# A change to a kernel

A Trainium2 kernel in raw Bass for eight cores. Each change is traced through the code before it is run; then its result is given, and at the end why.

## The inputs

From the reference program:

~~~python
D_MODEL = 1024
BATCH = 1
SEQ = 512
DEPTH = 1
MLA_HEADS = 8
MLA_NOPE = 64
MLA_ROPE = 32
MLA_V = 64
MLA_Q_RANK = 384
MLA_KV_RANK = 256
RET_HEADS = 4
RET_DK = 64
RET_DV = 128
RET_CHUNK = 128
FF_DIM = 2816
Q_BLOCK = 128
ROPE_BASE = 10000.0
NORM_EPS = 1e-6
GN_EPS = 1e-6
IN_SIZES = (MLA_Q_RANK, MLA_KV_RANK, MLA_ROPE,
            RET_HEADS * RET_DK, RET_HEADS * RET_DK, RET_HEADS * RET_DV, RET_HEADS * RET_DV,
            D_MODEL, D_MODEL)
IN_WIDTH = sum(IN_SIZES)
kernel_name = "hybrid_mla_retention_gated_macaron"
_drawn_inputs = setup_inputs
def setup_inputs(seed: int = 0) -> dict:
    key = jax.random.key(seed)
    ks = jax.random.split(key, 24)
    f32 = jnp.float32
    def w(k, shape, fan_in):
        return jax.random.normal(k, (DEPTH,) + shape, f32) * (fan_in ** -0.5)
    def gain(k, n):
        return 1.0 + 0.02 * jax.random.normal(k, (DEPTH, n), f32)
    return {
        "x": jax.random.normal(ks[0], (BATCH, SEQ, D_MODEL), f32),
        "positions": jnp.broadcast_to(jnp.arange(SEQ, dtype=jnp.int32), (BATCH, SEQ)),
        "ffn1_pre_w": gain(ks[1], D_MODEL),
        "ffn1_w1": w(ks[2], (D_MODEL, 2 * FF_DIM), D_MODEL),
        "ffn1_w2": w(ks[3], (FF_DIM, D_MODEL), FF_DIM),
        "ffn1_post_w": gain(ks[4], D_MODEL),
        "mix_pre_w": gain(ks[5], D_MODEL),
        "w_in": w(ks[6], (D_MODEL, IN_WIDTH), D_MODEL),
        "mla_q_norm_w": gain(ks[7], MLA_Q_RANK),
        "mla_w_uq": w(ks[8], (MLA_Q_RANK, MLA_HEADS * (MLA_NOPE + MLA_ROPE)), MLA_Q_RANK),
        "mla_kv_norm_w": gain(ks[9], MLA_KV_RANK),
        "mla_w_ukv": w(ks[10], (MLA_KV_RANK, MLA_HEADS * (MLA_NOPE + MLA_V)), MLA_KV_RANK),
        "ret_gn_w": gain(ks[11], RET_HEADS * RET_DV),
        "w_branch_mla": w(ks[12], (MLA_HEADS * MLA_V, D_MODEL), MLA_HEADS * MLA_V),
        "w_branch_ret": w(ks[13], (RET_HEADS * RET_DV, D_MODEL), RET_HEADS * RET_DV),
        "w_out": w(ks[14], (D_MODEL, D_MODEL), D_MODEL),
        "mix_post_w": gain(ks[15], D_MODEL),
        "ffn2_pre_w": gain(ks[16], D_MODEL),
        "ffn2_w1": w(ks[17], (D_MODEL, 2 * FF_DIM), D_MODEL),
        "ffn2_w2": w(ks[18], (FF_DIM, D_MODEL), FF_DIM),
        "ffn2_post_w": gain(ks[19], D_MODEL),
    }
def setup_inputs(seed=0):
    import zlib
    import numpy as np
    out = dict(_drawn_inputs(seed))
    spreads = {}
    factors = {'ffn1_post_w': 3.93,
     'mla_q_norm_w': 8.0,
     'mla_kv_norm_w': 8.0,
     'ret_gn_w': 32.568,
     'mix_post_w': 11.041,
     'ffn2_pre_w': 19.289,
     'ffn2_post_w': 34.744}
    for name, (base, spread) in spreads.items():
        noise = np.random.default_rng([zlib.crc32(name.encode()), seed]).standard_normal(out[name].shape)
        drawn = base * np.exp(spread * noise) if base else spread * noise
        out[name] = __import__('jax').numpy.asarray(drawn.astype(out[name].dtype))
    for name, factor in factors.items():
        out[name] = (out[name] * factor).astype(out[name].dtype)
    return out
~~~

## The kernel

This version passes the check below. Parts that the changes do not touch are left out, as marked.

~~~python
import math
import concourse.bass as bass
from concourse import mybir
F32 = mybir.dt.float32
F32R = mybir.dt.float32r
I32 = mybir.dt.int32
ACT = mybir.ActivationFunctionType
ALU = mybir.AluOpType
AX = mybir.AxisListType
CORES = 8
P = 128
D = 1024
KD = D // P
T = 512
TB = T // P
OWN = T // CORES
FF = 2816
NJ = FF // P
PART = [8, 7, 7]
PART0 = [0, 8, 15]
QR, KVR = 384, 256
NQ, NKV = QR // P, KVR // P
HEADS, NOPE, ROPE, DV = 8, 64, 32, 64
DQK = NOPE + ROPE
# ... lines 25 to 27 left out
MASKED = -1e30
HALF = D // 2
HP = HEADS // 2
# ... lines 31 to 37 stand in the diff
UF1 = 0
# ... lines 39 to 44 stand in the diff
                 ("uq", NQ, HEADS * P, 2), ("br", 4, D, 2), ("bm", 4, D, 2), ("wo", KD, D, 2)]
                + [(f"w1_{i}", KD, 4 * w, 1) for i, w in enumerate(W1_COLS)] + [("w2", NJ, D, 2)])
OWN_UNITS = [(name, k0, min(step, rows - k0), width) for name, rows, width, step in OWN_PRODUCTS
# ... lines 48 to 58 left out
SLOT_OF = [INPUT_SLOTS[n - OWN_UNIT0["uq"]] if u[0] == "uq" else
# ... lines 60 to 62 left out
PRE1, POST1, PREM, CKV = 0, 1, 3, 5
SPLIT = {POST1: 1}
CHUNKS = [KD, KD, 1, KD, KD, NKV]
FIRST_HALF = (POST1, PREM)
SQ0 = [sum(CHUNKS[:n]) for n in range(len(CHUNKS) + 1)]
# ... lines 68 to 70 left out
for _name, _n in (("pre1", KD), ("post1", KD), ("prem", KD), ("qn", NQ), ("kvn", NKV), ("gn", RH),
                  ("pre2", KD), ("eps", 1), ("eps4", 1), ("freq_m", 1), ("sign_m", 1),
                  ("freq_r", 1), ("sign_r", 1), ("half_pi", 1)):
    COLS[_name] = _at
    _at += _n
NCOLS = _at
# ... lines 77 to 99 left out
def pi_parts(n):
    rest, out = 2 * math.pi, []
    for i in range(n):
        step = 2.0 ** (-9 - 12 * i)
        part = math.floor(rest / step) * step if i < n - 1 else rest
# ... lines 105 to 111 stand in the diff
    def place(name, shape, dt):
        size = (math.prod(shape[1:]) * 4 + 31) // 32 * 32
        top[0] += size
        return at(name, shape, dt, top[0] - size)
# ... lines 116 to 123 stand in the diff
    xl = place("xl", [P, KD, T], F32R)
    fo = at("fo", [P, KD, T], F32, xh_at)
    sq = [place(f"sq{s}", [P, T], F32) for s in range(2)]
    av = [place(f"av{s}", [P, T], F32) for s in range(2)]
    acc_at = top[0]
    acc = place("acc", [P, T], F32)
    rsb = place("rsb", [P, T], F32)
# ... lines 131 to 133 left out
    ones, ident, pair = cst[:, 0:P], cst[:, P:2 * P], cst[:, 2 * P:3 * P]
# ... lines 135 to 139 left out
    (rown, rhalf, qss, qrms, qrec, cqfac, mrms, mrec, hrms, hrec, fss, frms, frec) = [
        place(n, [P, 1], F32) for n in ("rown rhalf qss qrms qrec cqfac mrms mrec hrms hrec fss frms frec").split()]
# ... lines 142 to 149 stand in the diff
    turns_hi = at("turns_hi", [P, T], F32, u + 110592)
# ... lines 151 to 199 left out
    psum = nc.alloc_psum_tensor("psum", [P, 8, T], F32)
    COL, BC, SECOND = 6, 7, 3
    def g(name, i=0, rows=slice(0, P)):
        return gain[rows, COLS[name] + i:COLS[name] + i + 1]
    def gains(name, n):
        return gain[:, COLS[name]:COLS[name] + n]
    sems = ("blank_ready first0 first1 first_hi first_lo raw0 raw1 raw2 raw3 cols_landed cst_landed hi_ready "
            "lo_ready unit_used x0 x1 x2 x3 x4 x5 x6 x7 xh_ready xl_ready sq_ready acc_ready col_ready "
            "rms_ready rc_ready dg_ready bc_ready rsb_ready rscol_ready gs_ready silu_ready sgr_ready a_ready "
            "ah_ready al_ready f_copied fs_ready h_ready pos_landed preloaded half_done chain act_chain "
# ... lines 210 to 216 stand in the diff
        e.matmul(dst, lhs_hi, rhs_hi, start=start, stop=False, skip_group_check=True)
        e.matmul(dst, lhs_hi, rhs_lo, start=False, stop=False, skip_group_check=True)
        return e.matmul(dst, lhs_lo, rhs_hi, start=False, stop=stop, skip_group_check=True)
    def bank_free(e, name):
        before = READ[name] - READERS[name]
        if before:
            e.wait_ge(S[f"bank{BANK[name]}_read"], before)
    def made(e, name):
        e.wait_ge(S["made"], MADE[name])
    def frees(ins, name):
        ins.then_inc(S[f"bank{BANK[name]}_read"], 1)
    def was_read(e, name):
        e.wait_ge(S[f"bank{BANK[name]}_read"], READ[name])
    def of(name, rows=slice(0, P), cols=slice(0, T)):
        return psum[rows, BANK[name], cols]
    A, B = slice(0, OWN), slice(OWN, P)
# ... lines 233 to 239 stand in the diff
        cols = slice(UNIT // 2 * half, UNIT // 2 * (half + 1))
        e.dma_start(raw[n0][:, cols], src[:, cols]).then_inc(S[f"raw{n0}" if half else f"first{n0}"], 16)
    def split_hi_half(e, n0, half):
        cols = slice(UNIT // 2 * half, UNIT // 2 * (half + 1))
        e.wait_ge(S[f"raw{n0}" if half else f"first{n0}"], 16)
        e.activation(whi[n0][:, cols], raw[n0][:, cols], ACT.Copy).then_inc(S["hi_ready" if half else "first_hi"], 1)
    def split_lo_half(e, n0, half):
        cols = slice(UNIT // 2 * half, UNIT // 2 * (half + 1))
# ... lines 248 to 264 stand in the diff
        return whi[n0 % RING][:, P * k:P * k + P], wlo[n0 % RING][:, P * k:P * k + P]
# ... lines 266 to 272 left out
    def square(e, n, i, src, cols=slice(0, T)):
        slots = 4 if n in BY_HALVES else 2
        if i >= slots:
            e.wait_ge(S["acc_ready"], AC0[n] + i - slots + 1)
        elif n:
            e.wait_ge(S["col_ready"], n - 1 if n == PREM + 1 else n)
        if i == 2 and n == PREM:
            e.wait_ge(S["al_ready"], NJ)
        e.activation(square_at(n, i)[:, cols], src, ACT.Square).then_inc(S["sq_ready"], 1)
    def accumulate(e, n, i):
        if i == CHUNKS[n] - 1 and n in AS_IT_IS:
            return
        e.wait_ge(S["sq_ready"], SQ0[n] + i + 1)
        t = slice(0, T) if n == POST1 and i < KD - SPLIT[n] else tokens_of(n)
        src = square_at(n, i)[:, t]
        if i == 0 and n - 1 != POST1:
            if n:
                e.wait_ge(S["col_ready"], n - 1 if n == PREM + 1 else n)
            e.tensor_copy(acc[:, t], src).then_inc(S["acc_ready"], 1)
        else:
            e.wait_ge(S["acc_ready"], AC0[n] + i)
            e.tensor_tensor(acc[:, t], acc[:, t], src, ALU.add).then_inc(S["acc_ready"], 1)
# ... lines 295 to 330 left out
        elif n in (POST1, PREM + 1, CKV):
# ... lines 332 to 342 left out
    def keep_rs(e, n):
# ... lines 344 to 347 left out
        e.activation(rsb[:, t], psum[:, BC, t], ACT.Copy).then_inc(S["rsb_ready"], 1)
    PRE = ("pre1", "prem")
    def entered(s, half, k):
        return k + 1 if s == 0 else KD + KD * half + k + 1
    def enter_act(e, s, k, half=0):
        t = HALVES[half] if s else slice(0, T)
        if s == 0:
            if k == 0:
                e.wait_ge(S["cols_landed"], 16)
# ... lines 357 to 375 stand in the diff
    WARM_START = 28
    block = nc.Block()
    with block as block:
        @block.sync
        def _(sp):
            load_half(sp, wf1[0], 0, 0)
            sp.dma_start(gain[:], cols).then_inc(S["cols_landed"], 16)
            for k in range(KD):
                sp.dma_start(hres[:, k, :], x[:, k, :]).then_inc(S[f"x{k}"], 16)
# ... lines 385 to 389 left out
            load(sp, wf1[2], 2)
# ... lines 391 to 398 stand in the diff
                name, _, rows_in, width = OWN_UNITS[n]
                slot = SLOT_OF[n]
                if TURN_OF[n] > 1:
                    done, value = RELEASE[max(m for m in range(n) if SLOT_OF[m] == slot)]
                    sp.wait_ge(S[done], value)
                elif slot < EARLY_SLOTS:
                    sp.wait_ge(S["unit_used"], UM - 2 + (slot >= 2) + (slot >= 3))
                elif slot in INPUT_SLOTS:
                    sp.wait_ge(S["unit_used"], UNIT_OF["rv1"] + 1)
# ... lines 408 to 438 left out
        def _(pe):
            def first_units(s, n0, banks):
                for half in range(2 if s else 1):
                    t = HALVES[half] if s else slice(0, T)
                    lags = [LAG if s and half == 0 and c == 2 else 0 for c in range(len(banks))]
                    for step in range(KD + max(lags)):
                        if step < KD:
                            pe.wait_ge(S["xl_ready"], entered(s, half, step))
                        for c, dst in enumerate(banks):
# ... lines 448 to 451 left out
                                pe.wait_ge(S["first_lo"], n0 + c + 1)
# ... lines 453 to 459 stand in the diff
                            sum_columns(pe, (POST1 + 1, PREM)[half])
                        if s and step == CAST_AT[half]:
                            broadcast(pe, (POST1 + 1, PREM)[half])
            def unit8(n0, dst, ks=range(KD)):
                if ks[0] == 0:
# ... lines 465 to 471 stand in the diff
            for _ in range(WARM_START):
# ... lines 473 to 477 left out
            sum_columns(pe, PRE1)
# ... lines 479 to 501 stand in the diff
            for half in range(2):
                t = HALVES[half]
                pe.wait_ge(S["sq_ready"], SQ0[POST1] + KD - 2 + half)
                for j, (n, k, last) in enumerate(tiles_of):
                    if k == 0:
                        pe.wait_ge(S["lo_ready"], n + 1)
                    hi, lo = tile(n, k)
# ... lines 509 to 763 left out
        def _(act):
# ... lines 765 to 776 left out
            preload(act, ACT.Sqrt)
# ... lines 778 to 799 stand in the diff
            last_out(act, 0)
# ... lines 801 to 926 left out
            def gate(i):
                made(act, f"g{i}")
                act.wait_ge(S["h2_factor"], 1)
                if i >= 2:
                    was_read(act, f"u{i - 2}")
                w = slice(0, W1_COLS[i])
                frees(act.activation(silu2[:, i % 2, w], of(f"g{i}", cols=w), ACT.Silu, scale=hrec[:]), f"g{i}")
# ... lines 934 to 949 left out
        def _(dve):
# ... lines 951 to 955 left out
            def rotation_angle(t):
                if t == 0:
                    dve.wait_ge(S["pos_landed"], 16)
                    for i, name in enumerate(("freq_m", "freq_r")):
                        link(dve.tensor_scalar(angle[:, i, :], posi[:], g(name), None, ALU.mult))
                a = angle[:, t, :]
                magic = 1.5 * 2.0 ** 23
                link(dve.tensor_scalar(turns[:], a, 1 / (2 * math.pi), magic, ALU.mult, ALU.add))
                link(dve.tensor_scalar(turns[:], turns[:], magic, None, ALU.subtract))
                link(dve.tensor_scalar(turns_hi[:], turns[:], 1 / 4096.0, magic, ALU.mult, ALU.add))
                link(dve.tensor_scalar(turns_hi[:], turns_hi[:], magic, None, ALU.subtract))
                link(dve.scalar_tensor_tensor(out=turns[:], in0=turns_hi[:], scalar=-4096.0, in1=turns[:],
                                              op0=ALU.mult, op1=ALU.add))
                for part in pi_parts(4):
                    for src, f in ((turns_hi, 4096.0), (turns, 1.0)):
                        link(dve.scalar_tensor_tensor(out=a, in0=src[:], scalar=-part * f, in1=a,
                                                      op0=ALU.mult, op1=ALU.add))
                link(dve.tensor_scalar(a, a, 3.1415925, -3.1415925, ALU.min, ALU.max))
# ... lines 974 to 981 left out
            for k in range(KD):
                accumulate(dve, PRE1, k)
                if k in SPLIT_AT:
# ... lines 985 to 1011 stand in the diff
                t = HALVES[half]
                for k in range(KD + 2):
                    if k < KD:
                        if k == 0:
                            dve.wait_ge(S["bc_ready"], POST1 + half + 1)
                        dve.tensor_tensor(fo[:, k, t], fo[:, k, t], psum[:, (BC, SECOND)[half], t],
                                          ALU.mult).then_inc(S["fs_ready"], 1)
# ... lines 1019 to 1024 stand in the diff
                        accumulate(dve, POST1 + 1, 0)
# ... lines 1026 to 1171 left out
                dve.tensor_tensor(mg[:, part], tm[:, part], tr[:, part], ALU.add).then_inc(S["merged"], 1)
# ... lines 1173 to 1215 left out
            dve.wait_ge(S["h2_ready"], 2)
            for i in range(2):
                part = slice(QUARTER * i, QUARTER * (i + 1))
                dve.scalar_tensor_tensor(out=fin[:, part], in0=mp[:, part], scalar=frec[:], in1=h2[:, part],
                                         op0=ALU.mult, op1=ALU.add).then_inc(S["fin_ready"], 1)
        @block.gpsimd
# ... lines 1222 to 1233 stand in the diff
                accumulate(pool, PREM + k // KD, k % KD)
                if k == KD - 1:
                    pool.wait_ge(S["lo_ready"], UM + 3)
                    split_lo(pool, UM + 3)
            pool.wait_ge(S["h_ready"], 2 * KD)
            pool.tensor_copy(hown[:].rearrange("p c h t -> p h c t"),
                             hres[:, :, 0:OWN].rearrange("p (h c) t -> p h c t", h=2)).then_inc(S["ho_ready"], 1)
# ... lines 1241 to 1249 left out
def kernel(**inputs):
# ... lines 1251 to 1254 left out
    def tiles(m, col_lists):
        t = m.reshape(-1, P, m.shape[1])
# ... lines 1257 to 1270 stand in the diff
    paired = [h for c in range(HP) for h in (c, c + HP)]
    def kv_unit(name):
        kind, i = name.rstrip("0123456789"), int(name[len(name.rstrip("0123456789")):] or 0)
        if kind in ("ckv", "rk"):
# ... lines 1275 to 1285 left out
    w1, w2 = w["ffn2_w1"][0], w["ffn2_w2"][0]
# ... lines 1287 to 1299 left out
    cols = np.zeros((P, NCOLS), np.float32)
# ... lines 1301 to 1305 left out
    for name, v in (("eps", EPS), ("eps4", 4 * EPS), ("half_pi", math.pi / 2),
# ... lines 1307 to 1309 left out
                    ("sign_r", np.where(p % 64 < 32, 1.0, -1.0))):
# ... lines 1311 to 1317 stand in the diff
    for core in range(CORES):
# ... lines 1319 to 1321 left out
        mask = np.tile(np.where(lag >= 0, 0.0, MASKED), (2, 1))
        lag = lag.T.reshape(TB, P, OWN).transpose(1, 0, 2)
        decay = np.stack([np.where(lag >= 0, np.exp(np.maximum(lag, 0) * np.log(1 - 2.0 ** (-5.0 - h))), 0.0)
                          for h in range(RH)], axis=1) * RDK ** -0.5
        in_maps.append({
            "x_t": np.ascontiguousarray(w["x"][0][order].T.reshape(KD, P, T).transpose(1, 0, 2)),
            "pos_b": np.ascontiguousarray(np.broadcast_to(w["positions"][0][order][None, :], (P, T))),
# ... lines 1329 to 1335 stand in the diff
    return np.concatenate([np.concatenate([r.results[c]["out_tok"][:OWN], r.results[c]["out_tok"][OWN:]], axis=1)
                           for c in range(CORES)])[None]
~~~

## The check

Each version is built for the chip and then run in the instruction-level simulator with its race detector on. The run must end, and the outputs must be finite and agree with the reference within bounds. A version can fail by a data race, a semaphore race, a deadlock, NaN or inf, wrong values, a read of memory that it has not written, or a refusal by the build. The simulator fills memory that was never written with NaN and refuses most reads of bytes that still belong to an earlier tile.

## Change 1, to the kernel above

~~~diff
--- before.py
+++ after.py
@@ -31,7 +31,8 @@
 QUARTER = HALF // 2
 BY_COLUMN = [half * HP + c for c in range(HP) for half in range(2)]
 UNIT = KD * P
-W1_UNITS, W2_UNITS = 2 * NJ, len(PART) * KD
+PLAIN = 6
+W1_UNITS, W2_UNITS = 2 * PLAIN, len(PART) * KD
 RING = 4
 HALVES = [slice(0, T // 2), slice(T // 2, T)]
 KV_UNITS = ["ckv0", "ckv1", "kr", "rk0", "rk1", "rv0", "rv1", "rv2", "rv3", "kn", "v"]
@@ -39,6 +40,22 @@
 UM = UF1 + W1_UNITS + W2_UNITS
 U_END = UM + len(KV_UNITS)
 UNIT_OF = {name: UM + i for i, name in enumerate(KV_UNITS)}
+FAST = range(PLAIN, NJ)
+STEPS = [("p1", PLAIN), ("p5", PLAIN)]
+for _j in FAST:
+    _next = [_j + 1] if _j + 1 < NJ else []
+    STEPS += [("p6", _j), ("p2", _j), *(("p1", _n) for _n in _next), ("p7", _j),
+              *(("p5", _n) for _n in _next), ("p3", _j), ("p4", _j)]
+STEP = {name: i for i, name in enumerate(STEPS)}
+LEFT = {"p1": "a11", "p2": "a12", "p3": "s4", "p4": "a22", "p5": "s1", "p6": "s2", "p7": "s3"}
+RIGHT = {"p1": "b11", "p2": "b21", "p3": "b22", "p4": "t4", "p5": "t1", "p6": "t2", "p7": "t3"}
+MOVING = ["b11", "t1", "b21", "b22", "t2", "t3", "t4"]
+SUMS = [name for name in STEPS if LEFT[name[0]][0] == "s"]
+SUM_AT_STEP = {name: i for i, name in enumerate(SUMS)}
+WSLOTS, STAGES, LEAD = 12, 4, 9
+KH = KD // 2
+BLOCK = KH * P
+TH = T // 2
 W1_COLS = [512, 512, 384]
 W1_COL0 = [0, 512, 1024]
 OWN_PRODUCTS = ([("cqrq", KD, QR + RH * RDK, 2), ("rg", KD, RH * RDV, 4), ("gm", KD, D, 2), ("gr", KD, D, 2),
@@ -105,7 +122,7 @@
         out.append(part)
         rest -= part
     return out
-def build(nc, x, pos, wf1, wkv, wown, cols, consts, rows, mask, decay, out):
+def build(nc, x, pos, wf1, wfast, wkv, wown, cols, consts, rows, mask, decay, out):
     top = [-(-nc.sbuf_base // 128) * 128]
     def at(name, shape, dt, offset):
         return nc.alloc_sbuf_tensor_at(name, shape, dt, offset=offset)
@@ -116,8 +133,10 @@
     raw_at = top[0]
     whi_at = raw_at + 4 * UNIT * RING
     lies = [(U_END - 1 - n) % RING for n in range(RING)]
+    def lies_at(i, s):
+        return raw_at + 4 * UNIT * (RING * i + lies[s])
     place("ring", [P, 3 * RING, UNIT], F32)
-    raw, whi, wlo = ([at(f"{n}{s}", [P, UNIT], dt, raw_at + 4 * UNIT * (RING * i + lies[s])) for s in range(RING)]
+    raw, whi, wlo = ([at(f"{n}{s}", [P, UNIT], dt, lies_at(i, s)) for s in range(RING)]
                      for i, (n, dt) in enumerate((("raw", F32), ("whi", F32R), ("wlo", F32R))))
     xh_at = top[0]
     xh = place("xh", [P, KD, T], F32R)
@@ -142,8 +161,23 @@
     (mx, nmx, lsum, linv) = [place(n, [P, HP], F32) for n in ("mx", "nmx", "lsum", "linv")]
     (ysum, yss, yrms, yrec, mss, hss) = [place(n, [P, 2], F32) for n in ("ysum", "yss", "yrms", "yrec", "mss", "hss")]
     u = -(-top[0] // 64) * 64
-    ah = at("ah", [P, NJ, T], F32R, u)
-    al = at("al", [P, NJ, T], F32R, u + 45056)
+    act1 = at("act1", [P, NJ, T], F32, u)
+    al = at("al", [P, NJ, T], F32R, u)
+    ah = at("ah", [P, NJ, T], F32R, u + 45056)
+    xh0 = at("xh0", [P, KD, T], F32R, u + 12288)
+    xl0 = at("xl0", [P, KD, T], F32R, u + 28672)
+    moving_at = ([(xh_at + 4096 * i, xh_at + 16384 + 4096 * i) for i in range(4)]
+                 + [(u + 65536 + 8192 * i, u + 69632 + 8192 * i) for i in range(3)])
+    xch, xcl, xcf = ({name: at(f"{n}_{name}", [P, KH, TH], dt, a[part]) for name, a in zip(MOVING, moving_at)}
+                     for n, part, dt in (("xch", 0, F32R), ("xcl", 1, F32R), ("xcf", 1, F32)))
+    stage_at = [(u + 45056, u + 49152), (lies_at(0, 0), lies_at(0, 1)), (lies_at(0, 2), lies_at(0, 3)),
+                (lies_at(2, 2), lies_at(2, 3))]
+    stage = [[at(f"stage{i}{h}", [P, 2, BLOCK], F32, a) for h, a in enumerate(pair)] for i, pair in enumerate(stage_at)]
+    slot_w = ([u + 57344, u + 61440] + [u + 90112 + 4096 * i for i in range(4)]
+              + [lies_at(1, 0), lies_at(2, 0), lies_at(1, 1), lies_at(2, 1), lies_at(1, 2), lies_at(1, 3)])
+    wsum = [at(f"wsum{i}", [P, BLOCK], F32, a + 2048) for i, a in enumerate(slot_w)]
+    swlo = [at(f"swlo{i}", [P, BLOCK], F32R, a + 2048) for i, a in enumerate(slot_w)]
+    swhi = [at(f"swhi{i}", [P, BLOCK], F32R, a) for i, a in enumerate(slot_w)]
     hres = at("hres", [P, KD, T], F32, u + 90112)
     angle = at("angle", [P, 2, T], F32, u + 106496)
     turns = at("turns", [P, T], F32, dg_at)
@@ -210,7 +244,10 @@
             "rope_args sin_ready cos_scaled cn_scaled cnh_ready cnl_ready kr_ready kr_spread rk_ready "
             "ho_ready made own_used mask_landed dec_landed postm_landed post2_landed out_landed cq_square "
             "cq_factor cqn_ready rqT_ready q_rope max_ready exp_ready inv_ready prob_ready y_root "
-            "yg_ready merged m_square h2_ready h2_square h2_factor f_square fin_ready").split()
+            "yg_ready merged m_square h2_ready h2_square h2_factor f_square fin_ready xn_ready t_ready "
+            "xch_ready xcl_ready s_ready combo_hi combo_lo combo_used seed_p6 seed_p3 seed_p4 gate1_ready "
+            "gate2_ready p5_kept sum_ready low_ready high_ready x_again").split()
+    sems += [f"stage{i}{h}_landed" for i in range(STAGES) for h in range(2)]
     sems += [f"bank{b}_read" for b in range(8)] + [f"own{i}" for i in range(SLOTS + len(INPUT_SLOTS))]
     S = {n: nc.alloc_semaphore(n) for n in sems}
     def s3(e, lhs_hi, lhs_lo, rhs_hi, rhs_lo, dst, start, stop):
@@ -233,7 +270,9 @@
     def o_block(i, rows):
         return of(f"o{i}", rows, slice(0, 2 * P)).rearrange("p (c t) -> p c t", c=2)[:, :, rows]
     def load(e, src, n0):
-        if n0 >= RING:
+        if n0 >= W1_UNITS and n0 < W1_UNITS + RING:
+            e.wait_ge(S["combo_lo"], STEP["p4", NJ - 3 + (n0 - W1_UNITS) // 2] + 1)
+        elif n0 >= RING:
             e.wait_ge(S["lo_ready"], n0 - RING + 1)
         e.dma_start(raw[n0 % RING][:], src).then_inc(S[f"raw{n0 % RING}"], 16)
     def load_half(e, src, n0, half):
@@ -248,17 +287,116 @@
         e.wait_ge(S["hi_ready" if half else "first_hi"], n0 + 1)
         e.tensor_tensor(wlo[n0][:, cols], raw[n0][:, cols], whi[n0][:, cols].bitcast(F32),
                         ALU.subtract).then_inc(S["lo_ready" if half else "first_lo"], 1)
+    def last_step(slot):
+        return max(i for i in range(len(STEPS)) if i % WSLOTS == slot)
+    def slot_free(e, i):
+        slot = i % WSLOTS
+        if i >= WSLOTS:
+            e.wait_ge(S["combo_used"], i - WSLOTS + 1)
+        elif slot >= 6:
+            e.wait_ge(S["unit_used"], W1_UNITS - RING + 1 + (0, 0, 1, 1, 2, 3)[slot - 6])
+        elif slot >= 2:
+            e.wait_ge(S["xcl_ready"], len(MOVING))
+    def landed(e, j, half):
+        q = j - PLAIN
+        e.wait_ge(S[f"stage{q % STAGES}{half}_landed"], 16 * (q // STAGES + 1))
+    def block_of(kind, j):
+        half, i = {"a21": (0, 0), "a22": (0, 1), "a11": (1, 0), "a12": (1, 1)}[kind]
+        return stage[(j - PLAIN) % STAGES][half][:, i, :], half
+    def summed(e, p, j):
+        e.wait_ge(S["s_ready"], SUM_AT_STEP[p, j] + 1)
+    def weight_sum(e, p, j):
+        i = STEP[p, j]
+        slot_free(e, i)
+        dst = wsum[i % WSLOTS][:]
+        for half in {"p5": (0,), "p6": (1,), "p7": (0, 1), "p3": (1,)}[p]:
+            landed(e, j, half)
+        if p == "p5":
+            ins = e.tensor_tensor(dst, block_of("a21", j)[0], block_of("a22", j)[0], ALU.add)
+        elif p == "p6":
+            summed(e, "p5", j)
+            ins = e.tensor_tensor(dst, wsum[STEP["p5", j] % WSLOTS][:], block_of("a11", j)[0], ALU.subtract)
+        elif p == "p7":
+            ins = e.tensor_tensor(dst, block_of("a11", j)[0], block_of("a21", j)[0], ALU.subtract)
+        else:
+            summed(e, "p6", j)
+            ins = e.tensor_tensor(dst, block_of("a12", j)[0], wsum[STEP["p6", j] % WSLOTS][:], ALU.subtract)
+        ins.then_inc(S["s_ready"], 1)
+    def weight_hi(e, i):
+        p, j = STEPS[i]
+        slot_free(e, i)
+        if (p, j) in SUM_AT_STEP:
+            summed(e, p, j)
+            src = wsum[i % WSLOTS][:]
+        else:
+            src, half = block_of(LEFT[p], j)
+            landed(e, j, half)
+        e.activation(swhi[i % WSLOTS][:], src, ACT.Copy).then_inc(S["combo_hi"], 1)
+    def weight_lo(e, i):
+        p, j = STEPS[i]
+        e.wait_ge(S["combo_hi"], i + 1)
+        src = wsum[i % WSLOTS][:] if (p, j) in SUM_AT_STEP else block_of(LEFT[p], j)[0]
+        if p == "p5":
+            summed(e, "p6", j)
+        if p == "p6":
+            summed(e, "p3", j)
+        e.tensor_tensor(swlo[i % WSLOTS][:], src, swhi[i % WSLOTS][:].bitcast(F32),
+                        ALU.subtract).then_inc(S["combo_lo"], 1)
+    def normal_half(name):
+        ks, t = {"b11": ((0, KH), 0), "b12": ((0, KH), 1), "b21": ((KH, KD), 0), "b22": ((KH, KD), 1)}[name]
+        return hres[:, ks[0]:ks[1], HALVES[t]]
+    def moving_sum(e, name):
+        e.wait_ge(S["xn_ready"], KH if name == "t1" else KD)
+        if name == "t1":
+            ins = e.tensor_tensor(xcf["t1"][:], normal_half("b12"), normal_half("b11"), ALU.subtract)
+        elif name == "t2":
+            e.wait_ge(S["t_ready"], 1)
+            ins = e.tensor_tensor(xcf["t2"][:], normal_half("b22"), xcf["t1"][:], ALU.subtract)
+        elif name == "t3":
+            ins = e.tensor_tensor(xcf["t3"][:], normal_half("b22"), normal_half("b12"), ALU.subtract)
+        else:
+            e.wait_ge(S["t_ready"], 2)
+            ins = e.tensor_tensor(xcf["t4"][:], normal_half("b21"), xcf["t2"][:], ALU.subtract)
+        ins.then_inc(S["t_ready"], 1)
+    def moving_hi(e, name):
+        if name[0] == "b":
+            e.wait_ge(S["xn_ready"], KH if name == "b11" else KD)
+        else:
+            e.wait_ge(S["t_ready"], int(name[1]))
+        src = normal_half(name) if name[0] == "b" else xcf[name][:]
+        e.activation(xch[name][:], src, ACT.Copy).then_inc(S["xch_ready"], 1)
+    def moving_lo(e, name):
+        e.wait_ge(S["xch_ready"], MOVING.index(name) + 1)
+        if name in ("t1", "t2"):
+            e.wait_ge(S["t_ready"], {"t1": 2, "t2": 4}[name])
+        src = normal_half(name) if name[0] == "b" else xcf[name][:]
+        e.tensor_tensor(xcl[name][:], src, xch[name][:].bitcast(F32), ALU.subtract).then_inc(S["xcl_ready"], 1)
+    def region(p, j):
+        bank, half = {"p1": (6 + j % 2, 0), "p2": (6 + j % 2, 0), "p6": (j % 2, 1), "p7": (j % 2, 1),
+                      "p3": (j % 2, 0), "p4": (2, 0), "p5": (3, 0)}[p]
+        return psum[:, bank, HALVES[half]]
+    def step_done(e, p, j):
+        e.wait_ge(S["combo_used"], STEP[p, j] + 1)
+    def pair_before(e, sem, j, back=2):
+        if j - back >= PLAIN:
+            e.wait_ge(S[sem], j - back - PLAIN + 1)
     def split_hi(e, n0):
         if n0 >= U_END:
             return
         e.wait_ge(S[f"raw{n0 % RING}"], 16 * (n0 // RING + 1))
         if n0 >= RING:
             e.wait_ge(S["unit_used"], n0 - RING + 1)
+        if W1_UNITS <= n0 < W1_UNITS + RING:
+            e.wait_ge(S["combo_used"], last_step(6 + (0, 2, 4, 5)[n0 - W1_UNITS]) + 1)
         e.activation(whi[n0 % RING][:], raw[n0 % RING][:], ACT.Copy).then_inc(S["hi_ready"], 1)
     def split_lo(e, n0):
         if n0 >= U_END:
             return
         e.wait_ge(S["hi_ready"], n0 + 1)
+        if W1_UNITS <= n0 < W1_UNITS + 2:
+            e.wait_ge(S["combo_used"], last_step(7 + 2 * (n0 - W1_UNITS)) + 1)
+        elif W1_UNITS <= n0 < W1_UNITS + RING:
+            e.wait_ge(S["combo_lo"], len(STEPS))
         e.tensor_tensor(wlo[n0 % RING][:], raw[n0 % RING][:], whi[n0 % RING][:].bitcast(F32),
                         ALU.subtract).then_inc(S["lo_ready"], 1)
     def tile(n0, k):
@@ -357,19 +495,20 @@
             e.wait_ge(S[f"x{k}"], 16)
         else:
             e.wait_ge(S["h_ready"], KD * half + k + 1)
-        e.activation(xh[:, k, t], hres[:, k, t], ACT.Copy, scale=g(PRE[s], k)).then_inc(S["xh_ready"], 1)
+        e.activation((xh if s else xh0)[:, k, t], hres[:, k, t], ACT.Copy, scale=g(PRE[s], k)).then_inc(S["xh_ready"], 1)
         if s and half:
             square(e, PREM + 1, k, hres[:, k, t], t)
     def enter_dve(e, s, k, half=0):
         t = HALVES[half] if s else slice(0, T)
         e.wait_ge(S["xh_ready"], entered(s, half, k))
-        e.scalar_tensor_tensor(out=xl[:, k, t], in0=hres[:, k, t], scalar=g(PRE[s], k),
-                               in1=xh[:, k, t].bitcast(F32), op0=ALU.mult, op1=ALU.subtract).then_inc(S["xl_ready"], 1)
+        e.scalar_tensor_tensor(out=(xl if s else xl0)[:, k, t], in0=hres[:, k, t], scalar=g(PRE[s], k),
+                               in1=(xh if s else xh0)[:, k, t].bitcast(F32), op0=ALU.mult, op1=ALU.subtract).then_inc(S["xl_ready"], 1)
     def last_out(e, half):
         t = HALVES[half]
         src = psum[:, 5 - half, t]
         square(e, POST1 + half, KD - 1 if half == 0 else 0, src, t)
         e.activation(fo[:, KD - 1, t], src, ACT.Copy, scale=g("post1", KD - 1)).then_inc(S["f_copied"], 1)
+    F_BANK = [4, 5, 0, 5, 4, 5, 4]
     SPLIT_AT = (1, 5)
     SUM_AT, CAST_AT = (1, 3), (4, 6)
     LAG = 2
@@ -391,8 +530,24 @@
             sp.dma_start(cst[:], consts).then_inc(S["cst_landed"], 16)
             load(sp, wf1[3], 3)
             sp.dma_start(posi[:], pos).then_inc(S["pos_landed"], 16)
-            for n in range(RING, UM):
+            for n in range(RING, W1_UNITS):
                 load(sp, wf1[n], n)
+            for j in FAST:
+                q = j - PLAIN
+                if q >= STAGES:
+                    sp.wait_ge(S["combo_lo"], STEP["p4", j - STAGES] + 1)
+                elif q == 1 or q == 2:
+                    sp.wait_ge(S["lo_ready"], W1_UNITS - RING + 2 * q)
+                elif q == 3:
+                    sp.wait_ge(S["unit_used"], W1_UNITS)
+                for half in range(2):
+                    sp.dma_start(stage[q % STAGES][half][:], wfast[q, :, half]).then_inc(
+                        S[f"stage{q % STAGES}{half}_landed"], 16)
+            for n in range(W1_UNITS, UM):
+                load(sp, wf1[n], n)
+                if n == W1_UNITS + 2 * RING:
+                    sp.wait_ge(S["combo_used"], len(STEPS))
+                    sp.dma_start(hres[:], x).then_inc(S["x_again"], 16)
             for n in range(UM, UM + RING):
                 load(sp, wkv[n - UM], n)
             def own(n):
@@ -453,7 +608,8 @@
                             if k == (0 if s else KD // 2) and half == 0:
                                 pe.wait_ge(S["lo_ready"], n0 + c + 1)
                             hi, lo = tile(n0 + c, k)
-                            mm = s3(pe, hi, lo, xh[:, k, t], xl[:, k, t], psum[:, dst, t], k == 0, k == KD - 1)
+                            mm = s3(pe, hi, lo, (xh if s else xh0)[:, k, t], (xl if s else xl0)[:, k, t],
+                                    psum[:, dst, t], k == 0, k == KD - 1)
                             if k == KD - 1 and (half or not s):
                                 mm.then_inc(S["unit_used"], 1)
                         if s and step == SUM_AT[half]:
@@ -465,7 +621,8 @@
                     pe.wait_ge(S["lo_ready"], n0 + 1)
                 for k in ks:
                     hi, lo = tile(n0, k)
-                    mm = s3(pe, hi, lo, xh[:, k, :], xl[:, k, :], dst, k == 0, k == KD - 1)
+                    mm = s3(pe, hi, lo, (xh if n0 >= UM else xh0)[:, k, :], (xl if n0 >= UM else xl0)[:, k, :],
+                            dst, k == 0, k == KD - 1)
                 if ks[-1] == KD - 1:
                     mm.then_inc(S["unit_used"], 1)
             pe.wait_ge(S["blank_ready"], 1)
@@ -479,23 +636,56 @@
             unit8(3, psum[:, 3, :], range(1, 3))
             broadcast(pe, PRE1)
             unit8(3, psum[:, 3, :], range(3, KD))
-            for j in range(2, NJ):
+            for j in range(2, PLAIN):
                 for up, done in enumerate(("gs_ready", "a_ready")):
                     pe.wait_ge(S[done], j - 1)
                     unit8(2 * j + up, psum[:, j % 2 + 2 * up, :])
+            def product(p, j):
+                i = STEP[p, j]
+                pe.wait_ge(S["combo_lo"], i + 1)
+                pe.wait_ge(S["xcl_ready"], MOVING.index(RIGHT[p]) + 1)
+                if p == "p1":
+                    pair_before(pe, "gate1_ready", j)
+                elif p == "p5":
+                    pe.wait_ge(S["a_ready"], PLAIN)
+                    pair_before(pe, "p5_kept", j, 1)
+                elif p in ("p6", "p2"):
+                    pe.wait_ge(S["seed_p6"], j - PLAIN + 1)
+                elif p == "p7":
+                    pe.wait_ge(S["seed_p3"], j - PLAIN + 1)
+                else:
+                    pe.wait_ge(S["seed_p4"], j - PLAIN + 1)
+                slot = i % WSLOTS
+                for k in range(KH):
+                    w = slice(P * k, P * k + P)
+                    mm = s3(pe, swhi[slot][:, w], swlo[slot][:, w], xch[RIGHT[p]][:, k, :], xcl[RIGHT[p]][:, k, :],
+                            region(p, j), k == 0 and p in ("p1", "p5"), k == KH - 1)
+                mm.then_inc(S["combo_used"], 1)
+            for p, j in STEPS:
+                product(p, j)
             nb = W1_UNITS
-            for m in range(KD - 1):
-                if m >= 2:
-                    pe.wait_ge(S["sq_ready"], SQ0[POST1] + m - 1)
+            for part, tiles_in in enumerate(PART):
+                for k in range(tiles_in):
+                    j = PART0[part] + k
+                    pe.wait_ge(S["al_ready"], j + 1)
+                    for m in range(2):
+                        n0 = nb + 2 * part + m
+                        if k == 0:
+                            pe.wait_ge(S["lo_ready"], n0 + 1)
+                        hi, lo = tile(n0, k)
+                        mm = s3(pe, hi, lo, ah[:, j, :], al[:, j, :], psum[:, F_BANK[m], :], j == 0, j == NJ - 1)
+                        if k == tiles_in - 1:
+                            mm.then_inc(S["unit_used"], 1)
+            for m in range(2, KD - 1):
+                if m >= 3:
+                    pe.wait_ge(S["sq_ready"], SQ0[POST1] + F_BANK[:m].index(F_BANK[m], m - 3 if m > 4 else 0) + 1)
                 for part, tiles_in in enumerate(PART):
                     n0 = nb + 3 * m + part
                     pe.wait_ge(S["lo_ready"], n0 + 1)
-                    if m < 2:
-                        pe.wait_ge(S["al_ready"], PART0[part] + tiles_in)
                     for k in range(tiles_in):
                         j = PART0[part] + k
                         hi, lo = tile(n0, k)
-                        mm = s3(pe, hi, lo, ah[:, j, :], al[:, j, :], psum[:, 4 + m % 2, :], j == 0, j == NJ - 1)
+                        mm = s3(pe, hi, lo, ah[:, j, :], al[:, j, :], psum[:, F_BANK[m], :], j == 0, j == NJ - 1)
                     mm.then_inc(S["unit_used"], 1)
             n0 = nb + 3 * (KD - 1)
             tiles_of = [(n0 + part, k, k == n - 1) for part, n in enumerate(PART) for k in range(n)]
@@ -778,22 +968,107 @@
             root(act, PRE1, D)
             preload(act, ACT.Silu)
             keep_rs(act, PRE1)
-            for j in range(NJ):
-                c = j % 2
+            def silu(j):
+                act.wait_ge(S["gs_ready"], j + 1)
+                act.activation(sq[j % 2][:], sq[j % 2][:], ACT.Silu).then_inc(S["silu_ready"], 1)
+            for j in range(2):
                 split_hi(act, 4 + 2 * j)
-                act.wait_ge(S["gs_ready"], j + 1)
-                act.activation(sq[c][:], sq[c][:], ACT.Silu).then_inc(S["silu_ready"], 1)
+                silu(j)
                 split_hi(act, 5 + 2 * j)
-                act.wait_ge(S["a_ready"], j + 1)
-                act.activation(ah[:, j, :], av[c][:], ACT.Copy).then_inc(S["ah_ready"], 1)
-            for m in range(KD - 1):
+            silu(2)
+            split_hi(act, 8)
+            moving_hi(act, "b11")
+            split_hi(act, 9)
+            moving_hi(act, "t1")
+            moving_hi(act, "b21")
+            moving_hi(act, "b22")
+            silu(3)
+            split_hi(act, 10)
+            moving_hi(act, "t2")
+            split_hi(act, 11)
+            weight_hi(act, 0)
+            weight_hi(act, 1)
+            moving_hi(act, "t3")
+            silu(4)
+            moving_hi(act, "t4")
+            for i in range(2, 6):
+                weight_hi(act, i)
+            silu(5)
+            for i in range(6, LEAD):
+                weight_hi(act, i)
+            def seed(sem, p, j, dst):
+                step_done(act, p, j)
+                act.activation(region(dst, j), region(p, j), ACT.Copy).then_inc(S[sem], 1)
+            def a_hi(j):
+                if j < 4:
+                    act.wait_ge(S["combo_lo"], STEP["p4", NJ - STAGES] + 1)
+                elif j >= 6:
+                    act.wait_ge(S["combo_used"], last_step((j - 6) // 2) + 1 if j < 10 else len(STEPS))
+                if j < PLAIN:
+                    act.wait_ge(S["a_ready"], j + 1)
+                else:
+                    act.wait_ge(S["low_ready"], j - PLAIN + 1)
+                    act.wait_ge(S["high_ready"], j - PLAIN + 1)
+                act.activation(ah[:, j, :], act1[:, j, :], ACT.Copy).then_inc(S["ah_ready"], 1)
+            for i, (p, j) in enumerate(STEPS):
+                if p == "p1":
+                    if j - PLAIN < 2:
+                        act.wait_ge(S["gs_ready"], j - 1)
+                    pair_before(act, "sum_ready", j)
+                    seed("seed_p6", "p1", j, "p6")
+                elif p == "p6":
+                    seed("seed_p3", "p6", j, "p3")
+                elif p == "p5":
+                    step_done(act, p, j)
+                    act.wait_ge(S["col_ready"], PRE1 + 1)
+                    pair_before(act, "sum_ready", j)
+                    act.activation(acc[:, HALVES[j % 2]], region("p5", j), ACT.Copy).then_inc(S["p5_kept"], 1)
+                elif p == "p7":
+                    if j == PLAIN:
+                        act.wait_ge(S["a_ready"], PLAIN)
+                    pair_before(act, "low_ready", j, 1)
+                    seed("seed_p4", "p7", j, "p4")
+                elif p == "p2":
+                    step_done(act, p, j)
+                    if j - PLAIN < 2:
+                        act.wait_ge(S["sgr_ready"], PLAIN)
+                    pair_before(act, "low_ready", j)
+                    act.activation(sq[j % 2][:, HALVES[0]], region("p2", j), ACT.Silu).then_inc(S["gate1_ready"], 1)
+                elif p == "p3":
+                    act.wait_ge(S["sum_ready"], j - PLAIN + 1)
+                    pair_before(act, "high_ready", j)
+                    act.activation(sq[j % 2][:, HALVES[1]], av[j % 2][:, HALVES[0]], ACT.Silu).then_inc(S["gate2_ready"], 1)
+                if i + LEAD < len(STEPS):
+                    weight_hi(act, i + LEAD)
+                elif i + LEAD - len(STEPS) in (0, 2, 4, 6):
+                    split_hi(act, W1_UNITS + (i + LEAD - len(STEPS)) // 2)
+                else:
+                    a_hi((i + LEAD - len(STEPS)) // 2)
+            u0 = W1_UNITS
+            a_hi(4)
+            for j in range(5, 15):
+                a_hi(j)
+            split_hi(act, u0 + 4)
+            split_hi(act, u0 + 5)
+            for j in range(15, NJ):
+                a_hi(j)
+            split_hi(act, u0 + 6)
+            split_hi(act, u0 + 7)
+            def f_out(m):
+                src = psum[:, F_BANK[m], :]
+                act.activation(fo[:, m, :], src, ACT.Copy, scale=g("post1", m)).then_inc(S["f_copied"], 1)
+                square(act, POST1, m, src)
+            act.wait_ge(S["unit_used"], u0 + 6)
+            f_out(0)
+            split_hi(act, u0 + 8)
+            f_out(1)
+            split_hi(act, u0 + 9)
+            for m in range(2, KD - 1):
                 u0 = W1_UNITS + 3 * m
                 split_hi(act, u0 + 4)
                 split_hi(act, u0 + 5)
                 act.wait_ge(S["unit_used"], u0 + 3)
-                src = psum[:, 4 + m % 2, :]
-                act.activation(fo[:, m, :], src, ACT.Copy, scale=g("post1", m)).then_inc(S["f_copied"], 1)
-                square(act, POST1, m, src)
+                f_out(m)
                 split_hi(act, u0 + 6)
             preload(act, ACT.Sqrt)
             act.wait_ge(S["half_done"], 1)
@@ -985,27 +1260,106 @@
                     split_lo(dve, 2 + SPLIT_AT.index(k))
             invert(dve, PRE1)
             dve.wait_ge(S["rsb_ready"], 1)
-            for j in range(NJ):
-                c = j % 2
+            def gate(j):
                 dve.wait_ge(S["unit_used"], 2 * j + 1)
                 if j >= 2:
                     dve.wait_ge(S["a_ready"], j - 1)
-                dve.tensor_tensor(sq[c][:], psum[:, c, :], rsb[:], ALU.mult).then_inc(S["gs_ready"], 1)
-                split_lo(dve, 4 + 2 * j)
+                    dve.wait_ge(S["sgr_ready"], j - 1)
+                dve.tensor_tensor(sq[j % 2][:], psum[:, j % 2, :], rsb[:], ALU.mult).then_inc(S["gs_ready"], 1)
+            def gated(j):
                 dve.wait_ge(S["sgr_ready"], j + 1)
                 dve.wait_ge(S["unit_used"], 2 * j + 2)
-                dve.tensor_tensor(av[c][:], psum[:, 2 + c, :], av[c][:], ALU.mult).then_inc(S["a_ready"], 1)
+                dve.tensor_tensor(act1[:, j, :], psum[:, 2 + j % 2, :], av[j % 2][:], ALU.mult).then_inc(S["a_ready"], 1)
+            def normalise(k):
+                dve.wait_ge(S["xl_ready"], KD)
+                dve.scalar_tensor_tensor(out=hres[:, k, :], in0=hres[:, k, :], scalar=g("pre1", k), in1=rsb[:],
+                                         op0=ALU.mult, op1=ALU.mult).then_inc(S["xn_ready"], 1)
+            for j in range(2):
+                gate(j)
+                split_lo(dve, 4 + 2 * j)
+                gated(j)
                 split_lo(dve, 5 + 2 * j)
+            for k in range(KH):
+                normalise(k)
+            gate(2)
+            for k in range(KH, KD):
+                normalise(k)
+            split_lo(dve, 8)
+            moving_lo(dve, "b11")
+            gated(2)
+            split_lo(dve, 9)
+            gate(3)
+            moving_lo(dve, "t1")
+            moving_lo(dve, "b21")
+            split_lo(dve, 10)
+            moving_lo(dve, "b22")
+            gated(3)
+            split_lo(dve, 11)
+            moving_lo(dve, "t2")
+            gate(4)
+            weight_lo(dve, 0)
+            moving_lo(dve, "t3")
+            moving_lo(dve, "t4")
+            gated(4)
+            for i in range(1, 6):
+                weight_lo(dve, i)
+            gate(5)
+            weight_lo(dve, 6)
+            gated(5)
+            for i in range(7, LEAD):
+                weight_lo(dve, i)
+            def high(j):
+                dve.wait_ge(S["gate2_ready"], j - PLAIN + 1)
+                dve.tensor_tensor(act1[:, j, HALVES[1]], sq[j % 2][:, HALVES[1]], av[j % 2][:, HALVES[1]],
+                                  ALU.mult).then_inc(S["high_ready"], 1)
+            def a_lo(j):
                 dve.wait_ge(S["ah_ready"], j + 1)
-                dve.tensor_tensor(al[:, j, :], av[c][:], ah[:, j, :].bitcast(F32), ALU.subtract).then_inc(S["al_ready"], 1)
-            for m in range(KD - 1):
+                dve.tensor_tensor(al[:, j, :], act1[:, j, :], ah[:, j, :].bitcast(F32), ALU.subtract).then_inc(S["al_ready"], 1)
+            for i, (p, j) in enumerate(STEPS):
+                if p == "p3":
+                    step_done(dve, p, j)
+                    if j - PLAIN < 2:
+                        dve.wait_ge(S["a_ready"], PLAIN)
+                    pair_before(dve, "high_ready", j)
+                    dve.wait_ge(S["p5_kept"], j - PLAIN + 1)
+                    dve.tensor_tensor(av[j % 2][:].rearrange("p (h t) -> p h t", h=2),
+                                      psum[:, j % 2, :].rearrange("p (h t) -> p h t", h=2),
+                                      acc[:, None, HALVES[j % 2]].broadcast_to([P, 2, TH]),
+                                      ALU.add).then_inc(S["sum_ready"], 1)
+                elif p == "p4":
+                    high(j)
+                    step_done(dve, p, j)
+                    dve.wait_ge(S["gate1_ready"], j - PLAIN + 1)
+                    dve.tensor_tensor(act1[:, j, HALVES[0]], sq[j % 2][:, HALVES[0]], region("p4", j),
+                                      ALU.mult).then_inc(S["low_ready"], 1)
+                if i + LEAD < len(STEPS):
+                    weight_lo(dve, i + LEAD)
+                elif i + LEAD - len(STEPS) in (1, 3, 5, 7):
+                    split_lo(dve, W1_UNITS + (i + LEAD - len(STEPS)) // 2)
+                elif i + LEAD > len(STEPS):
+                    a_lo((i + LEAD - len(STEPS)) // 2 - 1)
+            for j in range(4, 15):
+                a_lo(j)
+            u0 = W1_UNITS
+            split_lo(dve, u0 + 4)
+            split_lo(dve, u0 + 5)
+            for j in range(15, NJ):
+                a_lo(j)
+            split_lo(dve, u0 + 6)
+            split_lo(dve, u0 + 7)
+            rotation_angle(0)
+            accumulate(dve, POST1, 0)
+            split_lo(dve, u0 + 8)
+            accumulate(dve, POST1, 1)
+            split_lo(dve, u0 + 9)
+            for m in range(2, KD - 1):
                 u0 = W1_UNITS + 3 * m
                 split_lo(dve, u0 + 4)
                 split_lo(dve, u0 + 5)
                 accumulate(dve, POST1, m)
                 split_lo(dve, u0 + 6)
-                if m in (1, 3):
-                    rotation_angle(m // 2)
+                if m == 3:
+                    rotation_angle(1)
             accumulate(dve, POST1, KD - 1)
             invert(dve, POST1)
             for half in range(2):
@@ -1019,6 +1373,8 @@
                     if k >= 2:
                         enter_dve(dve, 1, k - 2, half)
                     if k < KD:
+                        if half == 0 and k == 0:
+                            dve.wait_ge(S["x_again"], 16)
                         dve.wait_ge(S["fs_ready"], KD * half + k + 1)
                         dve.tensor_tensor(hres[:, k, t], hres[:, k, t], fo[:, k, t], ALU.add).then_inc(S["h_ready"], 1)
                     if half == 0 and k == 4:
@@ -1222,12 +1578,26 @@
         def _(pool):
             pool.memset(rsb[:], 0.0).then_inc(S["blank_ready"], 1)
             pool.wait_ge(S["rsb_ready"], 1)
-            for j in range(NJ):
-                c = j % 2
+            def scaled(j):
                 pool.wait_ge(S["silu_ready"], j + 1)
                 if j >= 2:
-                    pool.wait_ge(S["al_ready"], j - 1)
-                pool.tensor_tensor(av[c][:], sq[c][:], rsb[:], ALU.mult).then_inc(S["sgr_ready"], 1)
+                    pool.wait_ge(S["a_ready"], j - 1)
+                pool.tensor_tensor(av[j % 2][:], sq[j % 2][:], rsb[:], ALU.mult).then_inc(S["sgr_ready"], 1)
+            scaled(0)
+            scaled(1)
+            moving_sum(pool, "t1")
+            scaled(2)
+            moving_sum(pool, "t2")
+            weight_sum(pool, *SUMS[0])
+            scaled(3)
+            moving_sum(pool, "t3")
+            moving_sum(pool, "t4")
+            scaled(4)
+            for name in SUMS[1:4]:
+                weight_sum(pool, *name)
+            scaled(5)
+            for name in SUMS[4:]:
+                weight_sum(pool, *name)
             split_lo(pool, UM + 1)
             split_lo(pool, UM + 2)
             for k in range(2 * KD):
@@ -1257,14 +1627,22 @@
         return [np.ascontiguousarray(t[:, :, c].transpose(1, 0, 2).reshape(P, -1)) for c in col_lists]
     def ffn_units(w1, w2):
         order = []
-        for j in range(NJ):
+        for j in range(PLAIN):
             order += [np.arange(P * j, P * j + P), FF + np.arange(P * j, P * j + P)]
         units = np.zeros((W1_UNITS + W2_UNITS, P, UNIT), w1.dtype)
         units[:W1_UNITS] = tiles(w1, order)
         for part, (k0, n) in enumerate(zip(PART0, PART)):
-            units[W1_UNITS + part::len(PART), :, :n * P] = tiles(
+            at_unit = [W1_UNITS + (2 * part + m if m < 2 else len(PART) * m + part) for m in range(KD)]
+            units[at_unit, :, :n * P] = tiles(
                 w2[P * k0:P * (k0 + n)], [np.arange(P * m, P * m + P) for m in range(KD)])
         return units
+    def ffn_pairs(w1):
+        pairs = np.zeros((len(FAST), P, 2, 2, BLOCK), w1.dtype)
+        for q, j in enumerate(FAST):
+            up, down = tiles(w1, [FF + P * j + np.arange(P), P * j + np.arange(P)])
+            pairs[q, :, 0] = up.reshape(P, 2, BLOCK)
+            pairs[q, :, 1] = down.reshape(P, 2, BLOCK)
+        return pairs
     w_in, uq, ukv = w["w_in"][0], w["mla_w_uq"][0], w["mla_w_ukv"][0]
     at = np.cumsum([0, QR, KVR, ROPE, RH * RDK, RH * RDK, RH * RDV, RH * RDV, D, D])
     half = ROPE // 2
@@ -1311,7 +1689,7 @@
         cols[:, COLS[name]] = v
     consts = np.concatenate([np.ones((P, P)), np.eye(P), p[:, None] % OWN == p[None, :] % OWN], axis=1).astype(np.float32)
     rows = np.stack([np.repeat(w[key][0].reshape(2, HALF), OWN, axis=0) for key in ("mix_post_w", "ffn2_post_w")], axis=1)
-    shared = {"w_ffn1": ffn_units(w["ffn1_w1"][0], w["ffn1_w2"][0]),
+    shared = {"w_ffn1": ffn_units(w["ffn1_w1"][0], w["ffn1_w2"][0]), "w_pairs": ffn_pairs(w["ffn1_w1"][0]),
               "w_kv": np.stack([kv_unit(n) for n in KV_UNITS]), "w_own": own_units,
               "cols": cols, "consts": consts, "rows": np.ascontiguousarray(rows)}
     in_maps = []
@@ -1329,7 +1707,7 @@
             "mask": mask.astype(np.float32), "decay": decay.astype(np.float32), **shared})
     nc = bacc.Bacc("TRN2", target_bir_lowering=False, num_devices=CORES)
     args = [nc.dram_tensor(n, in_maps[0][n].shape, mybir.dt.from_np(in_maps[0][n].dtype), kind="ExternalInput").ap()
-            for n in ("x_t", "pos_b", "w_ffn1", "w_kv", "w_own", "cols", "consts", "rows", "mask", "decay")]
+            for n in ("x_t", "pos_b", "w_ffn1", "w_pairs", "w_kv", "w_own", "cols", "consts", "rows", "mask", "decay")]
     args.append(nc.dram_tensor("out_tok", (P, HALF), F32, kind="ExternalOutput").ap())
     build(nc, *args)
     r = run(nc, in_maps, core_ids=list(range(CORES)))
~~~

### Trace

1. Hunks in order.
 - Constants: `PLAIN = 6`, so `W1_UNITS` becomes 12. `STEPS`, `SUMS`, `WSLOTS = 12`, `STAGES = 4` and `LEAD = 9` are new.
 - `build` gains the DRAM input `wfast`.
 - SBUF: `act1` shares `al`'s bytes, and `ah` sits at `u + 45056`. `xh0`/`xl0`, the moving blocks `xch/xcl/xcf`, `stage` and the slots `wsum/swlo/swhi` are overlaid on ring, `xh`/`xl`, `ah` and `hres`.
 - Semaphores: `xn_ready`, `t_ready`, `s_ready`, `combo_*`, the seeds, `gate*`, `x_again`, and others.
 - Helpers: `load` and `split_*` get waits; `weight_sum`, `weight_hi`, `weight_lo`, `moving_*` and `region` are new.
 - `enter_*` uses `xh0`/`xl0`. SP loads the pairs and reloads `hres`.
 - PE: six plain pairs, `product` over `STEPS`, and a reordered second matmul using `F_BANK`.
 - ACT, DVE and Pool get hand-ordered queues. The host packs `w_pairs`.

2. The step list by hand.
 - `STEPS = [("p1", PLAIN), ("p5", PLAIN)]` gives indices 0 and 1. The loop for j=6 appends p6_6 (2), p2_6 (3), p1_7 (4), p7_6 (5), p5_7 (6), p3_6 (7), p4_6 (8). Then p6_7 is 9.
 - Length is 16·7 = 112; the last step is p4_21 at 111.
 - `SUMS` keeps p5, p6, p7 and p3, in order p5_6, p6_6, p7_6, p5_7, p3_6, p6_7. So `SUM_AT_STEP["p3", 6]` is 4.

3. Is the algebra right?
 - p6's region holds p1 + p6 (U2), p7 continues it to U3, and p3's region holds U2 + p3.
 - DVE adds p5 to both halves, giving C12 and C22. p4 with `t4 = b21 - t2` adds to U3 for C21, and p2 gives C11.
 - Rows a1x come from stage half 1 (gate columns) and a2x from half 0 (up). The products in `high` and in the p4 branch match gate times up. Values are sound.

4. Do the seeded PSUM regions accumulate?
 - ACT writes leave `has_written` alone, and the Trainium skill's PSUM page says a matmul without `first_mm` adds only where the bit is set.
 - Banks 0, 1 and 2 were last covered by `unit8` across all 512 columns. Only p1 (banks 6/7) and p5 (bank 3) use `start` during the steps. The bits stay set.

5. Bank sharing.
 - ACT reads p7's half of bank j%2 while PE might enter p3 in the same bank. p3 falls into the `else` branch, `pe.wait_ge(S["seed_p4"], j - PLAIN + 1)`, which orders it.
 - DVE's read of bank j%2 is followed by writes for j+2, held by `pair_before(act, "sum_ready", j)`. No collision shows.

6. Overlays.
 - Slots 2 to 5 lie on `hres`; `slot_free` waits `xcl_ready` 7, after every reader of the normalised x.
 - Slots 6 to 11 lie on `whi`/`wlo` of units 8 to 11, with waits of 9, 9, 10, 10, 11, 12 on `unit_used`.
 - Stages 1 and 2 wait for `lo_ready` 10 and 12, stage 3 for `unit_used` 12.
 - `act1[:, j]` for j<6 ends at u+12288, exactly where `xh0` starts.
 - `hres` is reloaded after `combo_used` 112 and read after `x_again`. These are ordered.

7. Start-up queues, run against each other. First the part that moves.
 - DVE passes `gate(0)` to `gated(1)`, normalises, then `gate(2)`, `gated(2)`, `gate(3)`, `gated(3)`.
 - `moving_lo` for t1 needs `t_ready` 2, from Pool after `scaled(2)`. For t2 it needs `t_ready` 4, from Pool after `scaled(3)`. Both arrive.
 - `gate(4)` is DVE's fifth `gs_ready` increment. ACT then runs `silu(4)`, Pool runs `scaled(4)`, and DVE reaches `gated(4)`.

8. The next DVE lines are `for i in range(1, 6): weight_lo(dve, i)` and only then `gate(5)`.
 - i=1 is p5_6: `summed(e, "p6", j)` needs `s_ready` 2. Pool gives that with `for name in SUMS[1:4]`, p6_6 first. Slot 2 needs `xcl_ready` 7, already met. It passes.
 - i=2 is p6_6: `if p == "p6": summed(e, "p3", j)` needs `s_ready` ≥ 4+1 = 5.

9. Who supplies the fifth `s_ready`?
 - The only increment is `ins.then_inc(S["s_ready"], 1)` in `weight_sum`, called only on Pool. `SUMS[0]` and `SUMS[1:4]` give 4.
 - The fifth, p3_6, is `SUMS[4]`, issued after `scaled(5)`.
 - `scaled(5)` starts with `pool.wait_ge(S["silu_ready"], j + 1)`, that is 6.

10. Who supplies the sixth `silu_ready`?
 - ACT's `silu(5)`, after `weight_hi` 2 to 5. These need `s_ready` no higher than 3 (p7_6 at index 5), so ACT does arrive there.
 - `silu(5)` waits `act.wait_ge(S["gs_ready"], j + 1)`, that is 6. The printed increments of `gs_ready` are in DVE's `gate`, and only gates 0 to 4 have run.
 - `gate(5)` stands behind `weight_lo(dve, 2)` in DVE's own queue.

11. Could anything break the ring?
 - The skill's PSUM page gives ScalarE, VectorE and GpSimd strict FIFO queues, and a blocked wait holds what follows it.
 - The cycle is: DVE `weight_lo(2)` waits for Pool's p3_6 sum; Pool `scaled(5)` waits for ACT's `silu(5)`; ACT waits for DVE's `gate(5)`; DVE reaches that only after `weight_lo(2)`.
 - Each step waits for a count that no other printed line raises. Timing does not enter.

12. Would the steady loop stall in the same way?
 - For p6 of pair m (index 7m+2), DVE issues `weight_lo` at loop index 7m−7. It needs the p3 sum at 7m+7, whose slot needs `combo_used` 7m−4.
 - PE can reach that from seeds and evacuations already done. Only the start-up order closes a ring.

13. Weighing. Algebra, PSUM bits, bank order and overlays hold where traced. The start-up cycle among DVE, Pool and ACT is met on every schedule, before the first `product` can pass p5_6. The forecast is a deadlock.

Verdict before the run: it deadlocks (chance of passing: 3 in 100).

### Result

The version deadlocked.

~~~text
DeadlockException: Deadlock detected!
simulate(): machine quiescent with 34 timeline(s) still parked — deadlock:
  core 0 I-285: parked on SemWait { wait: SyncWait { sync_type: semaphore, id: 188, ant_name: Some("combo_lo"), wait_mode: sem_ge_imm, wait_value: Some(9), wait_reg: None }, receive_overhead_ns: 0 }
  core 0 I-4296: parked on SemWait { wait: SyncWait { sync_type: semaphore, id: 133, ant_name: Some("gs_ready"), wait_mode: sem_ge_imm, wait_value: Some(6), wait_reg: None }, receive_overhead_ns: 8 }
  core 0 I-5482: parked on SemWait { wait: SyncWait { sync_type: semaphore, id: 186, ant_name: Some("s_ready"), wait_mode: sem_ge_imm, wait_value: Some(5), wait_reg: None }, receive_overhead_ns: 7 }
  core 0 I-6430: parked on SemWait { wait: SyncWait { sync_type: semaphore, id: 134, ant_name: Some("silu_ready"), wait_mode: sem_ge_imm, wait_value: Some(6), wait_reg: None }, receive_overhead_ns: 8 }
  core 0 I-897: parked on SemWait { wait: SyncWait { sync_type: semaphore, id: 136, ant_name: Some("a_ready"), wait_mode: sem_ge_imm, wait_value: Some(6), wait_reg: None }, receive_overhead_ns: 29 }
[cut]
~~~

## Trying a fix

Steps 8 to 11 found it: `s_ready` 5, `silu_ready` 6 and `gs_ready` 6 are that ring. Pool must issue `SUMS[4]` before `scaled(5)`. Separately, the last step gives 111 + 9 - 112 = 8, so ACT's loop already calls `a_hi(4)`, and the next call repeats it.

~~~diff
--- before.py
+++ after.py
@@ -1046,5 +1046,4 @@
                     a_hi((i + LEAD - len(STEPS)) // 2)
             u0 = W1_UNITS
-            a_hi(4)
             for j in range(5, 15):
                 a_hi(j)
@@ -1594,8 +1593,8 @@
             moving_sum(pool, "t4")
             scaled(4)
-            for name in SUMS[1:4]:
+            for name in SUMS[1:5]:
                 weight_sum(pool, *name)
             scaled(5)
-            for name in SUMS[4:]:
+            for name in SUMS[5:]:
                 weight_sum(pool, *name)
             split_lo(pool, UM + 1)
~~~

The p3_6 sum needs only `s_ready` 3, its landed block and `unit_used` 9, all supplied without `silu(5)`. `weight_lo(6)` needs `s_ready` 6, which follows `scaled(5)` once `gate(5)` has run. Dropping the repeated `a_hi(4)` makes `ah_ready` end at 22 and match each `a_lo`, where a race would have shown. Left-out lines or an unseen overlay in the newly reached steps remain the risk. Chance of passing: 80 in 100.

The patched version passed the check.

The run confirms that the start-up ring is gone and the step loop runs to its end; the patched version was not run on a chip. The patch cures the fault and adds no wait. The forecast names one count wrongly: the p3_6 sum waits by `summed(e, "p6", j)` for `s_ready` 2, not 3, since `SUM_AT_STEP["p6", 6]` is 1. Pool issues that p6_6 sum earlier in its own list, so the argument stands. It gives up only Pool's order, `scaled(5)` now standing behind the p3_6 sum. The deleted `a_hi(4)` is a separate mend: no run had it alone, so the race that the forecast names is read from the code, not shown.

## Why change 1 failed

The deciding rule is in the code: each engine's list runs in order, and the Trainium skill's PSUM page calls the ScalarE, VectorE and GpSimd queues strict FIFO. A wait may therefore not depend on an increment that stands behind it through other queues. Before the change the three engines went through the same `for j in range(NJ)` in step, with no weight sums between the gates.

The second fault has its own rule: a count stands for one item only if each item raises it once. With `a_hi(4)` issued twice, `ah_ready` runs one ahead of the tiles from there on.

A chip would hang in the ring as well: the skill's hang page lists unsatisfiable semaphore waits as a cause. Not run.

The trace in hindsight. The forecast was right, by the right cause: steps 8 to 11 give exactly the three waits of the ring, and the passing run bears them out.

Step 12 is false at one place: "the p3 sum at 7m+7" holds for pairs 0 to 14, but in the last pair's stretch of steps no p1 and p5 of a next pair stand before p3, so its p3 is at 110, not 112. Step 1's list of overlaid bytes is short: `xh0` and `xl0` lie on the bytes of `act1` and `al`, from `u + 12288` to `u + 45056`. Step 7 puts the normalising before `gate(2)`, but its second half, `range(KH, KD)`, comes after it; the ring does not depend on this.

The trace missed the doubled `a_hi(4)`, once in the loop at i=111 and once after it. The spare `ah_ready` count lets `a_lo(5)` start early, and `al[4]` shares bytes with the `act1[4]` being reread. The patched version deletes the second call; the race itself was never run.

To carry over. When work is hand-ordered across in-order queues, write down for each wait in the start-up sequence which increment meets it and what stands before that increment on its own engine, then follow the chain until it ends or returns.
